# A change to a kernel

A Trainium2 kernel in Tile. Each change is traced through the code before it is run; then its result is given, and at the end why.

## The inputs

From the reference program:

~~~python
D_MODEL = 2048
BATCH = 1
SEQ = 256
DEPTH = 2
CHUNK = 64
N_MEM = 256
N_BRANCH = 4
BRANCH_WIDTH = D_MODEL // 4
HEAD_DIM = 128
N_HEADS = BRANCH_WIDTH // HEAD_DIM
IDX_HEADS = 8
IDX_DIM = 64
TOPK_MAX = 256
Q_BLOCK = 128
ROPE_BASE = 10000.0
EPS = 1e-6
W = BRANCH_WIDTH
SPLIT_SIZES = (W, W, W, W, IDX_HEADS * IDX_DIM, IDX_DIM, IDX_HEADS,
               W, W, W, W,
               W, W, W, W,
               W, W,
               N_BRANCH * D_MODEL)
IN_WIDTH = sum(SPLIT_SIZES)
DEPTH_2 = 1
MLA_HEADS = 8
Q_LORA = 512
KV_LORA = 512
QK_NOPE = 128
QK_ROPE = 64
V_DIM = 128
ROPE_THETA = 10000.0
DIL_HEADS = 8
DIL_DIM = 128
DIL_PATTERNS = ((128, 1), (512, 4), (2048, 16))
DIL_BLOCK = 64
N_BRANCH_2 = 2
D_FF = -(-8 * D_MODEL // (3 * 256)) * 256
RMS_EPS = 1e-6
NEG_INF = -1e30
D_IN = Q_LORA + KV_LORA + QK_ROPE + 3 * DIL_HEADS * DIL_DIM + N_BRANCH_2 * D_MODEL
_drawn_inputs = setup_inputs
def setup_inputs(seed=0):
    out = dict(first_inputs(seed))
    for name, value in second_inputs(seed + 1).items():
        if name != "x":
            out[name + "_2"] = value
    return out
def setup_inputs(seed=0):
    import zlib
    import numpy as np
    out = dict(_drawn_inputs(seed))
    spreads = {}
    factors = {'qk_norm_g': 8.0,
     'ret_norm_g': 4.703,
     'hgrn_norm_g': 5.03,
     'g_mix_2': 4.705,
     'b_gate_2': 8.0,
     'g_cq_2': 8.0,
     'g_ckv_2': 8.0,
     'g_q_nope_2': 8.0,
     'g_q_rope_2': 8.0,
     'g_k_nope_2': 8.0,
     'g_k_rope_2': 8.0,
     'g_q_dil_2': 8.0,
     'g_k_dil_2': 8.0,
     'g_ffn_2': 8.0}
    for name, (base, spread) in spreads.items():
        noise = np.random.default_rng([zlib.crc32(name.encode()), seed]).standard_normal(out[name].shape)
        drawn = base * np.exp(spread * noise) if base else spread * noise
        out[name] = jnp.asarray(drawn.astype(out[name].dtype))
    for name, factor in factors.items():
        out[name] = (out[name] * factor).astype(out[name].dtype)
    return out
~~~

## The kernel

This version passes the check below. Parts that the changes do not touch are left out, as marked.

~~~python
from contextlib import ExitStack
import numpy as np
import concourse.bass as bass
import concourse.tile as tile
from concourse import mybir
from concourse._compat import with_exitstack
F32 = mybir.dt.float32
F32R = mybir.dt.float32r
U8 = mybir.dt.uint8
AF = mybir.ActivationFunctionType
ALU = mybir.AluOpType
# ... lines 12 to 17 stand in the diff
DFF = 5632
EPS = 1e-6
NEG = -3.0e38
MASKED = -1.0e30
_COLS = {}
_n = 0
# ... lines 24 to 31 stand in the diff
NCOLS = _n
C_ID, C_ONE, C_END0 = 0, 128, 256
# ... lines 34 to 40 stand in the diff
    pe, dve, act, pool = nc.tensor, nc.vector, nc.scalar, nc.gpsimd
    def opn(stack, name, bufs=1, **kw):
        return stack.enter_context(tc.tile_pool(name=name, bufs=bufs, **kw))
    cp = opn(ctx, "cp")
    wp = opn(ctx, "wp")
    pm = opn(ctx, "pm", space=PSUM)
    pa = opn(ctx, "pa", space=PSUM)
    ah = cp.tile([P, KT, T], F32R, name="ah")
    al = cp.tile([P, KT, T], F32R, name="al")
    col = cp.tile([P, NCOLS], F32, name="col")
    cst = cp.tile([P, C_END0], F32, name="cst")
    rs = cp.tile([P, T], F32, name="rs")
    rc = cp.tile([P, 2], F32, name="rc")
    ssum = cp.tile([P, 2, T], F32, name="ssum")
    eps = cp.tile([P, 2], F32, name="eps")
    ident = cst[:, C_ID:C_ID + P]
    ones = cst[:, C_ONE:C_ONE + P]
    def cs(name, i=0):
        o, _ = _COLS[name]
        return col[:, o + i:o + i + 1]
    pool.dma_start(col, cols)
    pool.dma_start(cst, const1[:, :C_END0])
# ... lines 63 to 71 stand in the diff
        state["i"] += 1
        w = staged(wall[i, :, s * 1024:(s + 1) * 1024])
        for j in range(2):
            h = wp.tile([P, 512], F32R, name="wh", tag="wh", bufs=5)
            l = wp.tile([P, 512], F32R, name="wl", tag="wl", bufs=5)
            part = w[:, j * 512:(j + 1) * 512]
            with tc.high_priority():
                act.copy(h, part)
                dve.tensor_sub(l, part, h.bitcast(F32))
            yield h, l
# ... lines 82 to 94 left out
    def ntile(o, sh, sl, kt=KT, k0=0):
        for k in range(kt):
            h, l = units.get()
            mm3(o, h, l, sh[:, k0 + k], sl[:, k0 + k], k == 0, k == kt - 1)
    def stream_pair(sh, sl, kt=KT, n=2):
        ps = pm.tile([P, 2, T], F32, name="ps", tag="ps", bufs=4)
# ... lines 101 to 118 stand in the diff
    def bc(ap, n):
        return ap.unsqueeze(1).to_broadcast([P, n, T])
    def take_x(x, k0, g):
        for i in range(2):
            k = k0 + i
            act.activation(ah[:, k], x[:, i], AF.Identity, scale=cs(g, k))
            dve.scalar_tensor_tensor(al[:, k], x[:, i], cs(g, k), ah[:, k].bitcast(F32), ALU.mult, ALU.subtract)
    def add_sq(tp, x, k0):
        sq = tp.tile([P, 2, T], F32, name="xsq", tag="sh", bufs=2)
        act.activation(sq, x, AF.Square)
        if k0 == 0:
            pool.tensor_copy(ssum, sq)
        else:
            pool.tensor_tensor(ssum, ssum, sq, ALU.add)
    def x_scales():
        o = abank()
        for i in range(2):
# ... lines 136 to 167 stand in the diff
        s = tp.tile([P, 2, T], F32, name="zsig", tag="sh", bufs=3)
        act.activation(s, z, AF.Sigmoid)
        pool.tensor_tensor(z, z, s, ALU.mult)
        return z
    def split_to(h, l, src):
        act.copy(h, src)
        dve.tensor_sub(l, src, h.bitcast(F32))
    def flat(ap):
        return ap.rearrange("p a t -> p (a t)")
    def transposes(tp, p0, p1, a, full):
        o = abank([P, 4, P])
        pe.transpose(o[:, 0], p0[:, a, 0:P], ident)
        pe.transpose(o[:, 1], p1[:, a, 0:P], ident)
        n = 2
        if full:
            pe.transpose(o[:, 2], p0[:, a, P:2 * P], ident)
            n = 3
        pe.transpose(o[:, n], p1[:, a, P:2 * P], ident)
        n += 1
        pt = tp.tile([P, 4, P], F32, name="pt", tag="A", bufs=3)
        act.copy(pt[:, :n], o[:, :n])
        return pt
    def values(o, v0, v1, pt, full):
        pe.matmul(o, v0, pt[:, 0:2].rearrange("p a t -> p (a t)"), start=True, stop=False)
        if full:
# ... lines 193 to 214 stand in the diff
        return p
    b1 = ExitStack()
    c1 = opn(b1, "c1")
# ... lines 218 to 226 left out
    mk = c1.tile([P, 4, T], F32, name="mk")
    mv = c1.tile([P, 2, 512], F32, name="mv")
# ... lines 229 to 238 left out
    act.activation(lbw[:, 1:3], lbw[:, 1:3], AF.Exp)
    dve.tensor_tensor(lbw[:, 0], lbw[:, 1], lbw[:, 2], ALU.add)
    dve.reciprocal(lbw[:, 0], lbw[:, 0])
    dve.tensor_tensor(lbw[:, 1], lbw[:, 1], lbw[:, 0], ALU.mult)
    dve.tensor_tensor(lbw[:, 2], lbw[:, 2], lbw[:, 0], ALU.mult)
    dve.tensor_tensor(lbw[:, 2], lbw[:, 1], lbw[:, 2], ALU.add)
    dve.tensor_tensor(lbw[:, 4], lbw[:, 1], lbw[:, 1], ALU.subtract)
    dve.tensor_tensor(lbw[:, 5], lbw[:, 2], lbw[:, 1], ALU.subtract)
    dve.tensor_scalar(lbw[:, 6:8], lbw[:, 4:6], -1.0, 1.0, ALU.mult, ALU.add)
# ... lines 248 to 270 stand in the diff
        C = tp.tile([P, 2, T], F32, name="C", tag="kp", bufs=2)
        dve.tensor_tensor(C, ps, bc(rs, 2), ALU.mult)
        act.activation(C, C, AF.Sigmoid)
        for a in range(2):
            dve.tensor_scalar(C[:, a], C[:, a], lbw[:, 6 + l, hd + a:hd + a + 1], lbw[:, 4 + l, hd + a:hd + a + 1],
                              ALU.mult, ALU.add)
        kR = tp.tile([P, 4, T], F32, name="kR", tag="kq", bufs=3)
        kk, R = kR[:, 0:2], kR[:, 2:4]
        dve.tensor_scalar(kk, C, -1.0, 1.0, ALU.mult, ALU.add)
        pool.memset(R, 1.0)
        ps = stream_pair(ah, al)
# ... lines 282 to 284 left out
        A = tp.tile([P, 2, 3, P], F32, name="A", tag="A", bufs=3)
        o = abank([P, 2, 2, P])
        for a in range(2):
            for i in range(2):
                tt = slice(i * P, (i + 1) * P)
# ... lines 290 to 294 left out
        while half <= 128:
# ... lines 296 to 301 left out
            if half < 128:
# ... lines 303 to 307 left out
                for a in range(2):
                    for i in range(2):
                        tt = slice(i * P, (i + 1) * P)
                        pe.matmul(o[:, a, i], Tt[:, a, tt], Tt[:, a, tt], start=True, stop=True)
                for a in range(2):
                    dve.copy_predicated(A[:, a, 0:3:2], lm[:, lev].unsqueeze(1).to_broadcast([P, 2, P]), o[:, a])
            else:
                o = abank([P, 2, 2, P])
                for a in range(2):
                    pe.matmul(o[:, a, 0], Tt[:, a, 0:P], Tt[:, a, P:T], start=True, stop=True)
# ... lines 318 to 335 stand in the diff
        return v
    def retention(tp, l, p, v, br):
        hd = 2 * p
        kq = tp.tile([P, 4, T], F32, name="kq", tag="kq", bufs=3)
        for i in range(2):
            ps = stream_pair(ah, al)
            dve.tensor_tensor(kq[:, 2 * i:2 * i + 2], ps, bc(rs, 2), ALU.mult)
        sw = tp.tile([P, 4, T], F32, name="sw", tag="kq", bufs=3)
        pool.dma_start(sw[0:64], kq[64:128])
        pool.dma_start(sw[64:128], kq[0:64])
        pool.tensor_tensor(sw, sw, bc(sinT, 4), ALU.mult)
# ... lines 347 to 353 stand in the diff
            pe.matmul(o[:, 2], kq[:, a, P:T], kq[:, 2 + a, P:T], start=True, stop=True)
# ... lines 355 to 362 stand in the diff
        dve.tensor_tensor(kw, ps[:, 0], rs, ALU.mult)
        dve.tensor_copy(ki_t[0:64], kw[0:64])
        pool.dma_start(ki_b[64:128], kw[0:64])
        o = abank([P, 4, P])
        wi = tp.tile([P, 2, 8], F32, name="wi", tag="wi")
        for th in range(2):
            pe.transpose(o[:, th], kw[:, th * P:(th + 1) * P], ident)
# ... lines 370 to 375 left out
        for th in range(2):
            n = P * (th + 1)
            per = 512 // n
            sc = tp.tile([P, n], F32, name=f"sc{th}", tag=f"sc{th}")
            for h0 in range(0, 8, per):
# ... lines 381 to 386 left out
                for i in range(per):
# ... lines 388 to 390 left out
                    else:
                        dve.scalar_tensor_tensor(sc, rel[:, i], wi[:, th, h:h + 1], sc, ALU.mult, ALU.add)
            dve.memset(sc[0:64, n - 64:n], NEG)
            wk = tp.tile([P, n], F32, name=f"wk{th}", tag=f"wk{th}")
            for r in range(8):
                m8 = tp.tile([P, 8], F32, name="m8", tag="m8", bufs=2)
                src = sc if r == 0 else wk
                dve.max(m8, src)
                dve.match_replace(wk, m8, src, NEG)
            dve.tensor_tensor(wk, wk, sc, ALU.is_equal)
# ... lines 401 to 417 stand in the diff
            n = P * (th + 1)
            o = abank([P, 2, n])
            for a in range(2):
# ... lines 421 to 454 stand in the diff
        per = 16 // kt
        for j0 in range(0, KT, per):
            gts = []
            for j in range(j0, j0 + per, 2):
                ps = stream_pair(ah, al)
                g = lp.tile([P, 2, T], F32, name="gate", tag="gate", bufs=3)
                dve.tensor_tensor(g, ps, bc(rs, 2), ALU.mult)
                if bias0 is None:
# ... lines 463 to 491 left out
        tp = opn(s0, "x0")
# ... lines 493 to 499 left out
    for l in range(2):
# ... lines 501 to 505 left out
        with ExitStack() as ts:
# ... lines 507 to 516 left out
            br_a = branch_tiles("a")
            bias = index_bias(tp)
# ... lines 519 to 530 stand in the diff
            mg = [tp.tile([P, KT, T], F32R, name=f"mg{s}") for s in "hl"]
            gated(lp, br_m, 4, acc, False, fin=mg)
# ... lines 533 to 537 left out
    with ExitStack() as ls:
        lp = opn(ls, "lq")
        big = lp.tile([P, KT, T], F32, name="big")
        oa = [lp.tile([P, 8, T], F32R, name=f"oa{s}") for s in "hl"]
        ob = [lp.tile([P, 8, T], F32R, name=f"ob{s}") for s in "hl"]
        kn = big[:, 0:8]
        va = big[:, 8:16].rearrange("p (s a) t -> p s (a t)", s=2)
        with ExitStack() as ts:
# ... lines 546 to 553 stand in the diff
                for p in range(2):
                    ps = stream_pair(ah, al)
                    c = tp.tile([P, 2, T], F32, name="lat", tag="kp2", bufs=2)
                    dve.tensor_tensor(c, ps, bc(rs, 2), ALU.mult)
                    for a in range(2):
                        k = o0 + 2 * p + a
                        act.activation(ob[0][:, k], c[:, a], AF.Identity, scale=cs(gname, 2 * p + a))
                        dve.scalar_tensor_tensor(ob[1][:, k], c[:, a], cs(gname, 2 * p + a),
                                                 ob[0][:, k].bitcast(F32), ALU.mult, ALU.subtract)
                    if p == 0:
                        act.activation(ss, c, AF.Square)
                    else:
                        sq = tp.tile([P, 2, T], F32, name="lsq", tag="sh", bufs=3)
# ... lines 567 to 700 stand in the diff
            mg = [tp.tile([P, KT, T], F32R, name=f"mg2{s}") for s in "hl"]
            gated(lp, ob, 8, big, False, fin=mg, bias0=16)
            project(mg, tp, "g_ffn", xs[1], xs[2])
    with ExitStack() as ls:
# ... lines 705 to 707 left out
        for j in range(nf):
            ps = stream_pair(ah, al)
# ... lines 710 to 725 left out
for _name, _w in (
    ("a_q", 512), ("a_k", 512), ("a_v", 512), ("a_z", 512), ("a_qi", 512), ("a_ki", 64), ("a_wi", 8),
    ("b_q", 512), ("b_k", 512), ("b_v", 512), ("b_z", 512), ("c_f", 512), ("c_i", 512), ("c_q", 512), ("c_z", 512),
    ("m_q", 512), ("m_z", 512), ("gates", 4 * D),
# ... lines 730 to 732 left out
def _tiles(w):
    k, n = w.shape
    a = w.reshape(k // P, P, n // P, P).transpose(2, 0, 1, 3).reshape(-1, 16, P, P)
    return a.transpose(0, 2, 1, 3).reshape(-1, P, 2048)
# ... lines 737 to 748 stand in the diff
        def sec(name, p=None):
            o = _OFF[name]
            return w[:, o:o + 512] if p is None else w[:, o + 256 * p:o + 256 * (p + 1)]
        def gate(n):
            g0 = _OFF["gates"] + n * D
            wb = i["w_branch"][l, n]
            for j in range(0, KT, 4):
                out.append(_tiles(w[:, g0 + j * P:g0 + (j + 4) * P]))
                out.append(_tiles(wb[:, j * P:(j + 4) * P]))
        out.append(_wide(sec("c_i")))
        for p in range(2):
            out.extend(_tiles(sec(n, p)) for n in ("c_f", "c_q", "c_z"))
        out.append(_wide(sec("b_v")))
        for p in range(2):
            out.extend(_tiles(sec(n, p)) for n in ("b_k", "b_q", "b_z"))
        gate(2)
        kw = np.zeros((D, P), w.dtype)
# ... lines 766 to 777 stand in the diff
            mem(1)
        out.append(_tiles(i["w_out"][l]))
    w = i["w_in_2"][0]
    out.append(_tiles(w[:, 512:1024]))
# ... lines 782 to 798 stand in the diff
            out.append(_tiles(w[:, g0 + j * P:g0 + (j + 2) * P]))
            out.append(_tiles(wo[:, j * P:(j + 2) * P]))
    out.append(_tiles(i["w_o_2"][0]))
    gu = i["w_gate_up_2"][0].reshape(D, 2, DFF // P, P).transpose(0, 2, 1, 3).reshape(D, 2 * DFF)
    out.append(_tiles(gu))
    out.append(_tiles(i["w_down_2"][0]))
    return np.concatenate(out, 0)
def _columns(i):
    c = np.zeros((P, NCOLS), np.float32)
    def put(name, a):
        o, w = _COLS[name]
        c[:, o:o + w] = a
    for l in range(2):
        put(f"norm_g{l}", i["norm_g"][l].reshape(KT, P).T)
        put(f"qk_g{l}", i["qk_norm_g"][l].T)
        put(f"ret_g{l}", i["ret_norm_g"][l].T)
        put(f"hgrn_g{l}", i["hgrn_norm_g"][l].T)
        put(f"lb{l}", i["lb_logits"][l].T)
    put("g_mix", i["g_mix_2"][0].reshape(KT, P).T)
    put("g_ffn", i["g_ffn_2"][0].reshape(KT, P).T)
    put("b_gate", i["b_gate_2"][0].reshape(32, P).T)
    put("g_cq", i["g_cq_2"][0].reshape(4, P).T)
    put("g_ckv", i["g_ckv_2"][0].reshape(4, P).T)
# ... lines 822 to 828 stand in the diff
    ang = (np.arange(T, dtype=np.float32)[:, None] * inv[None, :]).astype(np.float64)
    c, s = np.cos(ang).T, np.sin(ang).T
    return np.concatenate([c, c], 0), np.concatenate([-s, s], 0)
def _constants():
    c1 = np.zeros((P, C_END1), np.float32)
    c1[:, C_ID:C_ID + P] = np.eye(P)
    c1[:, C_ONE:C_ONE + P] = 1.0
    cos, sin = _rope(128)
    c1[:, C_COS:C_COS + T] = cos
    c1[:, C_SIN:C_SIN + T] = sin
    t = np.arange(T)
    seen = (t[:, None] // 64) <= (t[None, :] // 64)
    for h in range(4):
        g = np.log1p(-(2.0 ** (-5.0 - h)))
        m = np.where(seen, np.exp(g * np.abs(t[:, None] - t[None, :])), 0.0) * 128.0 ** -0.5
        o = C_RET + h * 384
# ... lines 845 to 856 stand in the diff
        h = 1 << i
        lm[:, i] = (s // (2 * h) == u // (2 * h)) & (s % (2 * h) < h) & (u % (2 * h) >= h)
    d = np.abs(t[:, None] - t[None, :])
    cnt = (d <= 64).astype(np.float64)
    for dil in (4, 16):
        cnt += (d % dil == 0) & (d // dil <= 64)
    lc = np.where(cnt > 0, np.log(np.maximum(cnt, 1.0)), 0.0)
    b = np.stack([np.where(cnt > 0, lc - 2.0 ** -(h + 1.0) * d, MASKED) for h in range(8)])
    b = b.reshape(4, 2, 2, P, T).transpose(3, 0, 2, 1, 4).astype(np.float32)
    return c1, c2, lm, np.ascontiguousarray(b)
def kernel(**inputs):
# ... lines 868 to 870 left out
    c1, c2, lm, db = _constants()
# ... lines 872 to 885 left out
        nc.dram_tensor(n, a.shape, mybir.dt.from_np(a.dtype), kind="ExternalInput").ap() for n, a in arrays.items()
# ... lines 887 to 893 left out
~~~

## The check

Each version is built for the chip and then run in the instruction-level simulator with its race detector on. The run must end, and the outputs must be finite and agree with the reference within bounds. A version can fail by a data race, a semaphore race, a deadlock, NaN or inf, wrong values, a read of memory that it has not written, or a refusal by the build. The simulator fills memory that was never written with NaN and refuses most reads of bytes that still belong to an earlier tile. Tile gives a tile its slot at its first write; tiles of one tag take their slots in the order in which the code first writes them, while other ready work may be reordered; a deadlock over slots is found when the kernel is built.

## Change 1, to the kernel above

~~~diff
--- before.py
+++ after.py
@@ -12,6 +12,7 @@
 AX = mybir.AxisListType
 PSUM = bass.MemoryType.PSUM
 P = 128
+HS = 128.0 ** -0.5
 T = 256
 D = 2048
 KT = D // P
@@ -24,8 +25,8 @@
 for _name, _w in (
     ("norm_g0", 16), ("norm_g1", 16), ("qk_g0", 4), ("qk_g1", 4), ("ret_g0", 4), ("ret_g1", 4),
     ("hgrn_g0", 4), ("hgrn_g1", 4), ("lb0", 4), ("lb1", 4), ("g_mix", 16), ("b_gate", 32),
-    ("g_cq", 4), ("g_ckv", 4), ("g_qn", 1), ("g_kn", 1), ("g_qr", 1), ("g_kr", 1), ("g_qd", 1),
-    ("g_kd", 1), ("g_ffn", 16),
+    ("g_cq", 4), ("g_ckv", 4), ("g_qn", 1), ("g_kn", 1), ("g_qr", 64), ("g_kr", 64),
+    ("g_qd", 1), ("g_kd", 1), ("g_ffn", 16),
 ):
     _COLS[_name] = (_n, _w)
     _n += _w
@@ -34,7 +35,7 @@
 C_COS, C_SIN = 256, 512
 C_RET = 768
 C_END1 = C_RET + 4 * 384
-C2_COS, C2_SIN, C2_M64, C2_SWAP, C_END2 = 0, 256, 512, 640, 768
+C2_COS, C2_SIN, C_END2 = 0, 128, 256
 @with_exitstack
 def hybrid_kernel(ctx, tc, xt, memt, wall, cols, const1, const2, lmask, dilb, out):
     nc = tc.nc
@@ -63,9 +64,9 @@
     pool.memset(eps[:, 0:1], EPS)
     pool.memset(eps[:, 1:2], EPS * 128.0)
     state = {"i": 0}
-    def staged(src):
+    def staged(src, n=1024):
         w = wp.tile([P, 1024], F32, name="w", tag="w", bufs=5)
-        nc.sync.dma_start(w, src)
+        nc.sync.dma_start(w[:, :n], src)
         return w
     def parts():
         i, s = divmod(state["i"], 2)
@@ -101,18 +102,20 @@
         for i in range(n):
             ntile(ps[:, i], sh, sl, kt)
         return ps
-    def stream_v(sh, sl, kt=KT):
-        pss = [pm.tile([P, 512], F32, name="ps", tag="ps", bufs=4) for _ in range(2)]
+    def wide(sh, sl, kt=KT, n=1):
+        pss = [[pm.tile([P, 512], F32, name="ps", tag="ps", bufs=4) for _ in range(2)] for _ in range(n)]
         assert not units.left
-        k = 0
-        for _ in range(kt // 2):
-            for hh, ll in parts():
+        left = []
+        for k in range(kt):
+            for g in range(n):
+                if not left:
+                    left = list(parts())
+                hh, ll = left.pop(0)
                 for th in range(2):
                     tt = slice(th * P, (th + 1) * P)
-                    pe.matmul(pss[th], sh[:, k, tt], hh, start=k == 0, stop=False)
-                    pe.matmul(pss[th], sh[:, k, tt], ll, start=False, stop=False)
-                    pe.matmul(pss[th], sl[:, k, tt], hh, start=False, stop=k == kt - 1)
-                k += 1
+                    pe.matmul(pss[g][th], sh[:, k, tt], hh, start=k == 0, stop=False)
+                    pe.matmul(pss[g][th], sh[:, k, tt], ll, start=False, stop=False)
+                    pe.matmul(pss[g][th], sl[:, k, tt], hh, start=False, stop=k == kt - 1)
         return pss
     def abank(shape=None):
         return pa.tile(shape or [P, 2, T], F32, name="pa", tag="pa", bufs=4)
@@ -136,32 +139,42 @@
             pe.matmul(o[:, 0], ones, ssum[:, i], start=i == 0, stop=i == 1)
         act.activation(rs, o[:, 0], AF.Sqrt, scale=1.0 / D, bias=eps[:, 0:1])
         dve.reciprocal(rs, rs)
+        token_scale(rc, ssum, D)
+    def token_scale(dst, ss, n):
         q = abank([P, 4, P])
         for th in range(2):
             for i in range(2):
-                pe.matmul(q[:, th], ssum[:, i, th * P:(th + 1) * P], ones, start=i == 0, stop=i == 1)
-        act.activation(rc, q[:, 0:2, 0], AF.Sqrt, scale=1.0 / D, bias=eps[:, 0:1])
-        dve.reciprocal(rc, rc)
-    def row_scale(tp, src, name):
-        sq = tp.tile([P, 2, T], F32, name="sq_" + name, tag="sh", bufs=3)
-        act.activation(sq, src, AF.Square)
+                pe.matmul(q[:, th], ss[:, i, th * P:(th + 1) * P], ones, start=i == 0, stop=i == 1)
+        act.activation(dst, q[:, 0:2, 0], AF.Sqrt, scale=1.0 / n, bias=eps[:, 0:1])
+        dve.reciprocal(dst, dst)
+    def token_norm(tp, pss, nh, hd, name, scale=None):
+        ss = tp.tile([P, 2, nh], F32, name="ss_" + name, tag="ss", bufs=3)
+        for th in range(2):
+            sq = tp.tile([P, nh, hd], F32, name="sq_" + name, tag="sh", bufs=3)
+            src = pss[th].rearrange("p (h d) -> p h d", h=nh)
+            if scale is None:
+                act.activation(sq, src, AF.Square)
+            else:
+                act.activation(sq, src, AF.Square, scale=scale[:, th:th + 1])
+            dve.tensor_reduce(ss[:, th], sq, AX.X, ALU.add)
+        act.activation(ss, ss, AF.Sqrt, scale=1.0 / hd, bias=eps[:, 0:1])
+        dve.reciprocal(ss, ss)
+        ns = []
+        for th in range(2):
+            if scale is not None:
+                dve.tensor_scalar(ss[:, th], ss[:, th], scale[:, th:th + 1], None, ALU.mult)
+            n = tp.tile([P, nh, hd], F32, name="n_" + name, tag="vn", bufs=3)
+            src = pss[th].rearrange("p (h d) -> p h d", h=nh)
+            dve.tensor_tensor(n, src, ss[:, th].unsqueeze(2).to_broadcast([P, nh, hd]), ALU.mult)
+            ns.append(n)
+        return ns
+    def turned(ns, c0):
         o = abank()
-        pe.matmul(o.rearrange("p a t -> p (a t)"), ones, sq.rearrange("p a t -> p (a t)"), start=True, stop=True)
-        r = tp.tile([P, 2, T], F32, name="r_" + name, tag="rstd", bufs=2)
-        act.activation(r, o, AF.Sqrt, scale=1.0 / 128, bias=eps[:, 0:1])
-        dve.reciprocal(r, r)
-        return r
-    def col_scale(tp, src, name):
-        sq = tp.tile([P, 2, T], F32, name="sq_" + name, tag="sh", bufs=3)
-        act.activation(sq, src, AF.Square)
-        o = abank([P, 4, P])
         for a in range(2):
             for th in range(2):
-                pe.matmul(o[:, 2 * a + th], sq[:, a, th * P:(th + 1) * P], ones, start=True, stop=True)
-        r = tp.tile([P, 4], F32, name="c_" + name, tag="cscale", bufs=2)
-        act.activation(r, o[:, :, 0], AF.Sqrt, bias=eps[:, 1:2])
-        dve.reciprocal(r, r)
-        return r
+                src = ns[th].rearrange("p h d -> p (h d)")[:, c0 + a * P:c0 + (a + 1) * P]
+                pe.transpose(o[:, a, th * P:(th + 1) * P], src, ident)
+        return o
     def silu_z(tp, ps):
         z = tp.tile([P, 2, T], F32, name="z", tag="z", bufs=2)
         dve.tensor_tensor(z, ps, bc(rs, 2), ALU.mult)
@@ -193,22 +206,15 @@
             pe.matmul(o, v1, pt[:, 2:4].rearrange("p a t -> p (a t)"), start=False, stop=True)
         else:
             pe.matmul(o[:, P:2 * P], v1, pt[:, 2], start=False, stop=True)
-    def softmax_rows(tp, lg, n, name, scale=None, cst_scale=None):
+    def softmax_rows(tp, lg, n, name, cst_scale=None):
         nm = tp.tile([P, 2], F32, name="nm", tag="nm", bufs=4)
         su = tp.tile([P, 2], F32, name="su", tag="su", bufs=4)
         dve.tensor_reduce(nm, lg, AX.X, ALU.max, negate=True)
         p = tp.tile([P, 2, n], F32, name="p_" + name, tag="prob", bufs=3)
-        if scale is not None:
-            dve.tensor_tensor(nm, nm, scale, ALU.mult)
-        elif cst_scale is not None:
+        if cst_scale is not None:
             dve.tensor_scalar(nm, nm, cst_scale, None, ALU.mult)
         for a in range(2):
-            sc = 1.0
-            if scale is not None:
-                sc = scale[:, a:a + 1]
-            elif cst_scale is not None:
-                sc = cst_scale
-            act.activation(p[:, a], lg[:, a], AF.Exp, bias=nm[:, a:a + 1], scale=sc, accum_out=su[:, a:a + 1])
+            act.activation(p[:, a], lg[:, a], AF.Exp, bias=nm[:, a:a + 1], scale=cst_scale or 1.0, accum_out=su[:, a:a + 1])
         dve.reciprocal(su, su)
         for a in range(2):
             dve.tensor_scalar(p[:, a], p[:, a], su[:, a:a + 1], None, ALU.mult)
@@ -248,23 +254,23 @@
     def mem_kv(l, stack):
         with ExitStack() as ms:
             tp = opn(ms, f"mem{l}")
-            for c in range(4):
-                w = staged(memt[:, c * 4:(c + 1) * 4].rearrange("p k t -> p (k t)"))
-                for k in range(0, 4, 2):
-                    src = w[:, k * T:(k + 2) * T].rearrange("p (k t) -> p k t", t=T)
-                    act.copy(ah[:, c * 4 + k:c * 4 + k + 2], src)
-                    dve.tensor_sub(al[:, c * 4 + k:c * 4 + k + 2], src, ah[:, c * 4 + k:c * 4 + k + 2].bitcast(F32))
+            def take(c, n):
+                w = staged(memt[:, c:c + n].rearrange("p k t -> p (k t)"), n * T)
+                src = w[:, :n * T].rearrange("p (k t) -> p k t", t=T)
+                act.copy(ah[:, c:c + n], src)
+                dve.tensor_sub(al[:, c:c + n], src, ah[:, c:c + n].bitcast(F32))
+            c = 0
+            for n in (1, 1, 2, 2, 2, 2, 2, 2, 2):
+                take(c, n)
+                c += n
             gg = tp.tile([P, 1], F32, name="gg")
             dve.tensor_tensor(gg, cs(f"qk_g{l}", 2), cs(f"qk_g{l}", 3), ALU.mult)
+            ks, vs = wide(ah, al, n=2)
+            for th in range(2):
+                act.copy(mv[:, th], vs[th])
+            ns = token_norm(tp, ks, 4, P, "mk")
             for p in range(2):
-                ps = stream_pair(ah, al)
-                raw = tp.tile([P, 2, T], F32, name="mraw", tag="mraw", bufs=2)
-                act.copy(raw, ps)
-                r = row_scale(tp, raw, "mk")
-                dve.scalar_tensor_tensor(flat(mk[:, 2 * p:2 * p + 2]), flat(raw), gg, flat(r), ALU.mult, ALU.mult)
-            pss = stream_v(ah, al)
-            for th in range(2):
-                act.copy(mv[:, th], pss[th])
+                act.activation(mk[:, 2 * p:2 * p + 2], turned(ns, 2 * p * P), AF.Identity, scale=gg)
     def hgrn(tp, l, p, v, br):
         hd = 2 * p
         ps = stream_pair(ah, al)
@@ -318,18 +324,29 @@
                 act.copy(A[:, :, 1], o[:, :, 0])
             half *= 2
             lev += 1
-        y = abank()
-        for a in range(2):
-            values(y[:, a], v[:, 0, (hd + a) * P:(hd + a + 1) * P], v[:, 1, (hd + a) * P:(hd + a + 1) * P], A[:, a], False)
-        normed_branch(tp, y, [cs(f"hgrn_g{l}", hd + a) for a in range(2)], z, br, p)
-    def normed_branch(tp, y, g, z, br, p):
-        r = row_scale(tp, y, "y")
-        for a in range(2):
-            dve.scalar_tensor_tensor(r[:, a], y[:, a], g[a], r[:, a], ALU.mult, ALU.mult)
-        dve.tensor_tensor(r, r, z, ALU.mult)
+        normed_branch(tp, v, [A[:, 0], A[:, 1]], hd, [cs(f"hgrn_g{l}", hd + a) for a in range(2)], z, br, p)
+    def normed_branch(tp, v, ws, hd, g, z, br, p):
+        y = abank([P, 4, P])
+        for a in range(2):
+            v0, v1 = (v[:, i, (hd + a) * P:(hd + a + 1) * P] for i in range(2))
+            pe.matmul(y[:, a], ws[a][:, 0], v0, start=True, stop=True)
+            pe.matmul(y[:, 2 + a], ws[a][:, 1], v0, start=True, stop=False)
+            pe.matmul(y[:, 2 + a], ws[a][:, 2], v1, start=False, stop=True)
+        sq = tp.tile([P, 4, P], F32, name="sq_y", tag="sh", bufs=3)
+        ss = tp.tile([P, 4], F32, name="ss_y", tag="ss", bufs=3)
+        act.activation(sq, y, AF.Square)
+        dve.tensor_reduce(ss, sq, AX.X, ALU.add)
+        act.activation(ss, ss, AF.Sqrt, scale=1.0 / P, bias=eps[:, 0:1])
+        dve.reciprocal(ss, ss)
+        n = tp.tile([P, 4, P], F32, name="n_y", tag="vn", bufs=3)
+        dve.tensor_tensor(n, y, ss.unsqueeze(2).to_broadcast([P, 4, P]), ALU.mult)
+        o = turned([n[:, 0:2], n[:, 2:4]], 0)
+        r = tp.tile([P, 2, T], F32, name="yz", tag="yz", bufs=2)
+        for a in range(2):
+            dve.scalar_tensor_tensor(r[:, a], o[:, a], g[a], z[:, a], ALU.mult, ALU.mult)
         split_to(br[0][:, 2 * p:2 * p + 2], br[1][:, 2 * p:2 * p + 2], r)
     def v_tile(tp, name):
-        pss = stream_v(ah, al)
+        pss, = wide(ah, al)
         v = tp.tile([P, 2, 512], F32, name=name, tag="v", bufs=2)
         for th in range(2):
             act.activation(v[:, th], pss[th], AF.Identity, scale=rc[:, th:th + 1])
@@ -347,7 +364,7 @@
         dve.tensor_tensor(kq, kq, bc(cosT, 4), ALU.mult)
         dve.tensor_tensor(kq, kq, sw, ALU.add)
         z = silu_z(tp, stream_pair(ah, al))
-        y = abank()
+        ws = []
         for a in range(2):
             o = abank([P, 4, P])
             pe.matmul(o[:, 0:2].rearrange("p a t -> p (a t)"), kq[:, a, 0:P], kq[:, 2 + a], start=True, stop=True)
@@ -355,8 +372,8 @@
             S = tp.tile([P, 3, P], F32, name="S", tag="A", bufs=3)
             dve.tensor_tensor(S.rearrange("p a t -> p (a t)"), o[:, 0:3].rearrange("p a t -> p (a t)"),
                               retM[:, hd + a], ALU.mult)
-            values(y[:, a], v[:, 0, (hd + a) * P:(hd + a + 1) * P], v[:, 1, (hd + a) * P:(hd + a + 1) * P], S, False)
-        normed_branch(tp, y, [cs(f"ret_g{l}", hd + a) for a in range(2)], z, br, p)
+            ws.append(S)
+        normed_branch(tp, v, ws, hd, [cs(f"ret_g{l}", hd + a) for a in range(2)], z, br, p)
     def index_bias(tp):
         ps = stream_pair(ah, al, n=1)
         kw = tp.tile([P, T], F32, name="kw", tag="kw")
@@ -401,17 +418,12 @@
             dve.tensor_scalar(wk, wk, MASKED, None, ALU.mult)
             biases.append(wk)
         return biases
-    def sparse(tp, l, p, v, bias, gg, br):
+    def sparse(tp, l, p, v, bias, ks, qs, gg, br):
         hd = 2 * p
-        ps = stream_pair(ah, al)
         kp = tp.tile([P, 2, T], F32, name="ak", tag="kp", bufs=2)
-        dve.tensor_tensor(kp, ps, bc(rs, 2), ALU.mult)
-        r = row_scale(tp, kp, "ak")
-        dve.scalar_tensor_tensor(flat(kp), flat(kp), gg, flat(r), ALU.mult, ALU.mult)
-        ps = stream_pair(ah, al)
+        act.activation(kp, turned(ks, hd * P), AF.Identity, scale=gg)
         q = tp.tile([P, 2, T], F32, name="aq", tag="qp", bufs=2)
-        dve.tensor_tensor(q, ps, bc(rs, 2), ALU.mult)
-        c = col_scale(tp, q, "aq")
+        act.copy(q, turned(qs, hd * P))
         z = silu_z(tp, stream_pair(ah, al))
         probs = []
         for th in range(2):
@@ -421,34 +433,31 @@
                 pe.matmul(o[:, a], q[:, a, th * P:(th + 1) * P], kp[:, a, 0:n], start=True, stop=True)
             lg = tp.tile([P, 2, n], F32, name=f"lg{th}", tag="prob", bufs=3)
             for a in range(2):
-                dve.scalar_tensor_tensor(lg[:, a], o[:, a], c[:, 2 * a + th:2 * a + th + 1], bias[th], ALU.mult, ALU.add)
+                dve.scalar_tensor_tensor(lg[:, a], o[:, a], HS, bias[th], ALU.mult, ALU.add)
             probs.append(softmax_rows(tp, lg, n, f"a{th}"))
         y = abank()
         for a in range(2):
             pt = transposes(tp, probs[0], probs[1], a, False)
             values(y[:, a], v[:, 0, (hd + a) * P:(hd + a + 1) * P], v[:, 1, (hd + a) * P:(hd + a + 1) * P], pt, False)
-        yz = tp.tile([P, 2, T], F32, name="yz", tag="rstd", bufs=2)
+        yz = tp.tile([P, 2, T], F32, name="yz", tag="yz", bufs=2)
         dve.tensor_tensor(yz, y, z, ALU.mult)
         split_to(br[0][:, 2 * p:2 * p + 2], br[1][:, 2 * p:2 * p + 2], yz)
-    def memory(tp, l, p, br):
+    def memory(tp, l, p, qs, br):
         hd = 2 * p
+        q = tp.tile([P, 2, T], F32, name="mq", tag="qp", bufs=2)
+        act.copy(q, turned(qs, hd * P))
         z = silu_z(tp, stream_pair(ah, al))
-        ps = stream_pair(ah, al)
-        q = tp.tile([P, 2, T], F32, name="mq", tag="qp", bufs=2)
-        dve.tensor_tensor(q, ps, bc(rs, 2), ALU.mult)
-        c = col_scale(tp, q, "mq")
-        cv = c.rearrange("p (a th) -> p th a", th=2)
         probs = []
         for th in range(2):
             o = abank()
             for a in range(2):
                 pe.matmul(o[:, a], q[:, a, th * P:(th + 1) * P], mk[:, hd + a], start=True, stop=True)
-            probs.append(softmax_rows(tp, o, T, f"m{th}", scale=cv[:, th]))
+            probs.append(softmax_rows(tp, o, T, f"m{th}", cst_scale=HS))
         y = abank()
         for a in range(2):
             pt = transposes(tp, probs[0], probs[1], a, True)
             values(y[:, a], mv[:, 0, (hd + a) * P:(hd + a + 1) * P], mv[:, 1, (hd + a) * P:(hd + a + 1) * P], pt, True)
-        yz = tp.tile([P, 2, T], F32, name="yz", tag="rstd", bufs=2)
+        yz = tp.tile([P, 2, T], F32, name="yz", tag="yz", bufs=2)
         dve.tensor_tensor(yz, y, z, ALU.mult)
         split_to(br[0][:, 2 * p:2 * p + 2], br[1][:, 2 * p:2 * p + 2], yz)
     def gated(lp, br, kt, acc, first, fin=None, bias0=None):
@@ -519,12 +528,15 @@
             v = v_tile(tp, "av")
             gg = tp.tile([P, 1], F32, name="gga")
             dve.tensor_tensor(gg, cs(f"qk_g{l}", 0), cs(f"qk_g{l}", 1), ALU.mult)
+            ks = token_norm(tp, wide(ah, al)[0], 4, P, "ak", rc)
+            qs = token_norm(tp, wide(ah, al)[0], 4, P, "aq", rc)
             for p in range(2):
-                sparse(tp, l, p, v, bias, gg, br_a)
+                sparse(tp, l, p, v, bias, ks, qs, gg, br_a)
             gated(lp, br_b, 4, acc, False)
             br_m = branch_tiles("m")
+            qs = token_norm(tp, wide(ah, al)[0], 4, P, "mq", rc)
             for p in range(2):
-                memory(tp, l, p, br_m)
+                memory(tp, l, p, qs, br_m)
             gated(lp, br_a, 4, acc, False)
         with ExitStack() as ts:
             tp = opn(ts, f"u{l}")
@@ -546,8 +558,8 @@
             tp = opn(ts, "t2")
             tab2 = tp.tile([P, C_END2], F32, name="tab2")
             pool.dma_start(tab2, const2)
-            cos2, sin2 = tab2[:, 0:T], tab2[:, T:2 * T]
-            mean64, swap = tab2[:, C2_M64:C2_M64 + P], tab2[:, C2_SWAP:C2_SWAP + P]
+            cos2 = tab2[:, 0:128].rearrange("p (th d) -> p th d", th=2)
+            sin2 = tab2[:, 128:256].rearrange("p (th d) -> p th d", th=2)
             MS = (128.0 + 64.0) ** -0.5
             def latent(o0, gname):
                 ss = tp.tile([P, 2, T], F32, name="lss", tag="lss", bufs=2)
@@ -567,134 +579,110 @@
                         act.activation(sq, c, AF.Square)
                         pool.tensor_tensor(ss, ss, sq, ALU.add)
                 return ss
-            def latent_row(ss):
-                o = abank()
-                for i in range(2):
-                    pe.matmul(o[:, 0], ones, ss[:, i], start=i == 0, stop=i == 1)
-                r = tp.tile([P, T], F32, name="lr", tag="lr", bufs=2)
-                act.activation(r, o[:, 0], AF.Sqrt, scale=1.0 / 512, bias=eps[:, 0:1])
-                dve.reciprocal(r, r)
-                return r
-            def rope2(dst, src):
-                o = abank()
-                pe.matmul(o[:, 0], swap, src, start=True, stop=True)
-                t = tp.tile([P, T], F32, name="rp", tag="rp", bufs=2)
-                dve.tensor_tensor(t, o[:, 0], sin2, ALU.mult)
-                pool.tensor_tensor(dst, src, cos2, ALU.mult)
-                dve.tensor_tensor(dst, dst, t, ALU.add)
+            def rope2(ns, nh, g, name):
+                outs = []
+                gv = col[:, _COLS[g][0]:_COLS[g][0] + 64].unsqueeze(1).to_broadcast([P, nh, 64])
+                for th, x in enumerate(ns):
+                    dve.tensor_tensor(x, x, gv, ALU.mult)
+                    o = tp.tile([P, nh, 64], F32, name="ro_" + name, tag="vn", bufs=3)
+                    for i in range(2):
+                        h0, h1 = slice(32 * i, 32 * i + 32), slice(32 - 32 * i, 64 - 32 * i)
+                        sv = sin2[:, th, h0].unsqueeze(1).to_broadcast([P, nh, 32])
+                        dve.tensor_tensor(o[:, :, h0], x[:, :, h1], sv, ALU.mult)
+                    dve.tensor_tensor(x, x, cos2[:, th].unsqueeze(1).to_broadcast([P, nh, 64]), ALU.mult)
+                    dve.tensor_tensor(o, o, x, ALU.add)
+                    outs.append(o)
+                return outs
             skv = latent(0, "g_ckv")
-            rkv = latent_row(skv)
-            q = abank([P, 4, P])
-            for th in range(2):
-                for i in range(2):
-                    pe.matmul(q[:, th], skv[:, i, th * P:(th + 1) * P], ones, start=i == 0, stop=i == 1)
             rkc = tp.tile([P, 2], F32, name="rkc")
-            act.activation(rkc, q[:, 0:2, 0], AF.Sqrt, scale=1.0 / 512, bias=eps[:, 0:1])
-            dve.reciprocal(rkc, rkc)
+            token_scale(rkc, skv, 512)
             ps = stream_pair(ah, al, n=1)
             kr = tp.tile([P, T], F32, name="kr")
             dve.tensor_tensor(kr, ps[:, 0], rs, ALU.mult)
-            sq = tp.tile([P, T], F32, name="krsq", tag="rq", bufs=2)
-            act.activation(sq, kr, AF.Square)
+            o = abank([P, 4, P])
+            for th in range(2):
+                pe.transpose(o[:, th], kr[:, th * P:(th + 1) * P], ident)
+            kr2 = rope2(token_norm(tp, [o[:, 0], o[:, 1]], 2, 64, "kr"), 2, "g_kr", "kr")
             o = abank()
-            pe.matmul(o[:, 0], mean64, sq, start=True, stop=True)
-            r = tp.tile([P, T], F32, name="krr", tag="rr", bufs=2)
-            act.activation(r, o[:, 0], AF.Sqrt, bias=eps[:, 0:1])
-            dve.reciprocal(r, r)
-            dve.scalar_tensor_tensor(kr, kr, cs("g_kr"), r, ALU.mult, ALU.mult)
-            krr = tp.tile([P, T], F32, name="krrot")
-            rope2(krr, kr)
+            for th in range(2):
+                pe.transpose(o[:, 0, th * P:(th + 1) * P], kr2[th].rearrange("p h d -> p (h d)"), ident)
             kr_h = tp.tile([P, 2, T], F32, name="kr_h")
             pool.memset(kr_h, 0.0)
-            pool.tensor_copy(kr_h[0:64, 0], krr[0:64])
-            pool.tensor_copy(kr_h[64:128, 1], krr[64:128])
+            dve.tensor_copy(kr_h[0:64, 0], o[0:64, 0])
+            dve.tensor_copy(kr_h[64:128, 1], o[64:128, 0])
             scq = latent(4, "g_cq")
-            rq = latent_row(scq)
+            rqc = tp.tile([P, 2], F32, name="rqc")
+            token_scale(rqc, scq, 512)
             gn = tp.tile([P, 2], F32, name="gn")
             dve.tensor_tensor(gn[:, 0:1], cs("g_qn"), cs("g_kn"), ALU.mult)
             dve.tensor_tensor(gn[:, 1:2], cs("g_qd"), cs("g_kd"), ALU.mult)
-            for p in range(4):
-                ps = stream_pair(ob[0], ob[1], 4)
-                k = kn[:, 2 * p:2 * p + 2]
-                dve.tensor_tensor(k, ps, bc(rkv, 2), ALU.mult)
-                r = row_scale(tp, k, "kn")
-                dve.scalar_tensor_tensor(flat(k), flat(k), gn[:, 0:1], flat(r), ALU.mult, ALU.mult)
+            for g in range(2):
+                ns = token_norm(tp, wide(ob[0], ob[1], 4)[0], 4, P, "kn", rkc)
+                for p in range(2):
+                    act.activation(kn[:, 4 * g + 2 * p:4 * g + 2 * p + 2], turned(ns, 2 * p * P), AF.Identity, scale=gn[:, 0:1])
             for hf in range(2):
-                pss = stream_v(ob[0], ob[1], 4)
+                pss, = wide(ob[0], ob[1], 4)
                 for th in range(2):
                     act.activation(va[:, th, hf * 512:(hf + 1) * 512], pss[th], AF.Identity, scale=rkc[:, th:th + 1])
             cqh, cql = ob[0][:, 4:8], ob[1][:, 4:8]
-            for p in range(4):
-                ps = stream_pair(cqh, cql, 4)
-                qn = tp.tile([P, 2, T], F32, name="qn", tag="qn", bufs=2)
-                dve.tensor_tensor(qn, ps, bc(rq, 2), ALU.mult)
-                r = row_scale(tp, qn, "qn")
-                dve.tensor_tensor(qn, qn, r, ALU.mult)
-                ps = stream_pair(cqh, cql, 4, n=1)
-                qr = tp.tile([P, T], F32, name="qr", tag="qr", bufs=2)
-                dve.tensor_tensor(qr, ps[:, 0], rq, ALU.mult)
-                sq = tp.tile([P, T], F32, name="qrsq", tag="rq", bufs=2)
-                act.activation(sq, qr, AF.Square)
-                o = abank()
-                pe.matmul(o[:, 0], mean64, sq, start=True, stop=True)
-                r = tp.tile([P, T], F32, name="qrr", tag="rr", bufs=2)
-                act.activation(r, o[:, 0], AF.Sqrt, bias=eps[:, 0:1])
-                dve.reciprocal(r, r)
-                dve.scalar_tensor_tensor(qr, qr, cs("g_qr"), r, ALU.mult, ALU.mult)
-                qrr = tp.tile([P, T], F32, name="qrrot", tag="qrrot", bufs=2)
-                rope2(qrr, qr)
-                probs = []
-                for th in range(2):
-                    tt = slice(th * P, (th + 1) * P)
-                    o = abank()
+            ns = rope2(token_norm(tp, wide(cqh, cql, 4)[0], 8, 64, "qr", rqc), 8, "g_qr", "qr")
+            qr = tp.tile([P, 4, T], F32, name="qr")
+            for g in range(2):
+                act.copy(qr[:, 2 * g:2 * g + 2], turned(ns, 2 * g * P))
+            for g in range(2):
+                ns = token_norm(tp, wide(cqh, cql, 4)[0], 4, P, "qn", rqc)
+                for p in range(2 * g, 2 * g + 2):
+                    qn = tp.tile([P, 2, T], F32, name="qn", tag="qn", bufs=2)
+                    act.copy(qn, turned(ns, 2 * (p - 2 * g) * P))
+                    probs = []
+                    for th in range(2):
+                        tt = slice(th * P, (th + 1) * P)
+                        o = abank()
+                        for a in range(2):
+                            pe.matmul(o[:, a], qn[:, a, tt], kn[:, 2 * p + a], start=True, stop=False)
+                            pe.matmul(o[:, a], qr[:, p, tt], kr_h[:, a], start=False, stop=True)
+                        probs.append(softmax_rows(tp, o, T, f"l{th}", cst_scale=MS))
+                    y = abank()
                     for a in range(2):
-                        pe.matmul(o[:, a], qn[:, a, tt], kn[:, 2 * p + a], start=True, stop=False)
-                        pe.matmul(o[:, a], qrr[:, tt], kr_h[:, a], start=False, stop=True)
-                    probs.append(softmax_rows(tp, o, T, f"l{th}", cst_scale=MS))
-                y = abank()
-                for a in range(2):
-                    hd = 2 * p + a
-                    pt = transposes(tp, probs[0], probs[1], a, True)
-                    values(y[:, a], va[:, 0, hd * P:(hd + 1) * P], va[:, 1, hd * P:(hd + 1) * P], pt, True)
-                yz = tp.tile([P, 2, T], F32, name="yz2", tag="rstd", bufs=2)
-                act.copy(yz, y)
-                split_to(oa[0][:, 2 * p:2 * p + 2], oa[1][:, 2 * p:2 * p + 2], yz)
+                        hd = 2 * p + a
+                        pt = transposes(tp, probs[0], probs[1], a, True)
+                        values(y[:, a], va[:, 0, hd * P:(hd + 1) * P], va[:, 1, hd * P:(hd + 1) * P], pt, True)
+                    yz = tp.tile([P, 2, T], F32, name="yz2", tag="yz", bufs=2)
+                    act.copy(yz, y)
+                    split_to(oa[0][:, 2 * p:2 * p + 2], oa[1][:, 2 * p:2 * p + 2], yz)
             kd = tp.tile([P, 8, T], F32, name="kd")
             vd = tp.tile([P, 2, 1024], F32, name="vd")
-            for p in range(4):
-                ps = stream_pair(ah, al)
-                k = kd[:, 2 * p:2 * p + 2]
-                dve.tensor_tensor(k, ps, bc(rs, 2), ALU.mult)
-                r = row_scale(tp, k, "kd")
-                dve.scalar_tensor_tensor(flat(k), flat(k), gn[:, 1:2], flat(r), ALU.mult, ALU.mult)
+            for g in range(2):
+                ns = token_norm(tp, wide(ah, al)[0], 4, P, "kd", rc)
+                for p in range(2):
+                    act.activation(kd[:, 4 * g + 2 * p:4 * g + 2 * p + 2], turned(ns, 2 * p * P), AF.Identity, scale=gn[:, 1:2])
             for hf in range(2):
-                pss = stream_v(ah, al)
+                pss, = wide(ah, al)
                 for th in range(2):
                     act.activation(vd[:, th, hf * 512:(hf + 1) * 512], pss[th], AF.Identity, scale=rc[:, th:th + 1])
-            for p in range(4):
-                ps = stream_pair(ah, al)
-                q = tp.tile([P, 2, T], F32, name="dq", tag="qn", bufs=2)
-                dve.tensor_tensor(q, ps, bc(rs, 2), ALU.mult)
-                c = col_scale(tp, q, "dq")
-                probs = []
-                for th in range(2):
-                    bt = tp.tile([P, 2, T], F32, name="bt", tag="bt", bufs=3)
-                    nc.sync.dma_start(bt, dilb[:, p, th])
-                    o = abank()
-                    lg = tp.tile([P, 2, T], F32, name="dlg", tag="prob", bufs=3)
+            for g in range(2):
+                ns = token_norm(tp, wide(ah, al)[0], 4, P, "dq", rc)
+                for p in range(2 * g, 2 * g + 2):
+                    q = tp.tile([P, 2, T], F32, name="dq", tag="qn", bufs=2)
+                    act.copy(q, turned(ns, 2 * (p - 2 * g) * P))
+                    probs = []
+                    for th in range(2):
+                        bt = tp.tile([P, 2, T], F32, name="bt", tag="bt", bufs=3)
+                        nc.sync.dma_start(bt, dilb[:, p, th])
+                        o = abank()
+                        lg = tp.tile([P, 2, T], F32, name="dlg", tag="prob", bufs=3)
+                        for a in range(2):
+                            pe.matmul(o[:, a], q[:, a, th * P:(th + 1) * P], kd[:, 2 * p + a], start=True, stop=True)
+                        dve.scalar_tensor_tensor(flat(lg), flat(o), HS, flat(bt), ALU.mult, ALU.add)
+                        probs.append(softmax_rows(tp, lg, T, f"d{th}"))
+                    y = abank()
                     for a in range(2):
-                        pe.matmul(o[:, a], q[:, a, th * P:(th + 1) * P], kd[:, 2 * p + a], start=True, stop=True)
-                    for a in range(2):
-                        dve.scalar_tensor_tensor(lg[:, a], o[:, a], c[:, 2 * a + th:2 * a + th + 1], bt[:, a], ALU.mult, ALU.add)
-                    probs.append(softmax_rows(tp, lg, T, f"d{th}"))
-                y = abank()
-                for a in range(2):
-                    hd = 2 * p + a
-                    pt = transposes(tp, probs[0], probs[1], a, True)
-                    values(y[:, a], vd[:, 0, hd * P:(hd + 1) * P], vd[:, 1, hd * P:(hd + 1) * P], pt, True)
-                yz = tp.tile([P, 2, T], F32, name="yz3", tag="rstd", bufs=2)
-                act.copy(yz, y)
-                split_to(ob[0][:, 2 * p:2 * p + 2], ob[1][:, 2 * p:2 * p + 2], yz)
+                        hd = 2 * p + a
+                        pt = transposes(tp, probs[0], probs[1], a, True)
+                        values(y[:, a], vd[:, 0, hd * P:(hd + 1) * P], vd[:, 1, hd * P:(hd + 1) * P], pt, True)
+                    yz = tp.tile([P, 2, T], F32, name="yz3", tag="yz", bufs=2)
+                    act.copy(yz, y)
+                    split_to(ob[0][:, 2 * p:2 * p + 2], ob[1][:, 2 * p:2 * p + 2], yz)
             gated(lp, oa, 8, big, True, bias0=0)
         with ExitStack() as ts:
             tp = opn(ts, "u2")
@@ -737,12 +725,13 @@
 def _wide(w):
     k = w.shape[0]
     return w.reshape(k // 512, 4, P, 512).transpose(0, 2, 1, 3).reshape(-1, P, 2048)
+def _wide2(w):
+    return w.reshape(-1, 2, P, 1024).transpose(0, 2, 1, 3).reshape(-1, P, 2048)
 def _pieces(i):
     out = []
     def mem(l):
         w = i["w_mem_kv"][l]
-        out.append(_tiles(w[:, :512]))
-        out.append(_wide(w[:, 512:]))
+        out.append(_wide2(w))
     mem(0)
     for l in range(2):
         w = i["w_in"][l]
@@ -766,12 +755,11 @@
         kw[:, :72] = w[:, _OFF["a_ki"]:_OFF["a_ki"] + 72]
         out.append(_tiles(kw))
         out.append(_tiles(sec("a_qi")))
-        out.append(_wide(sec("a_v")))
-        for p in range(2):
-            out.extend(_tiles(sec(n, p)) for n in ("a_k", "a_q", "a_z"))
+        out.extend(_wide(sec(n)) for n in ("a_v", "a_k", "a_q"))
+        out.append(_tiles(sec("a_z")))
         gate(1)
-        for p in range(2):
-            out.extend(_tiles(sec(n, p)) for n in ("m_z", "m_q"))
+        out.append(_wide(sec("m_q")))
+        out.append(_tiles(sec("m_z")))
         gate(0)
         gate(3)
         if l == 0:
@@ -782,17 +770,12 @@
     out.append(_tiles(np.concatenate([w[:, 1024:1088], w[:, 1024:1088]], 1)))
     out.append(_tiles(w[:, 0:512]))
     kv = i["w_ukv_2"][0].reshape(512, 8, 256)
-    out.append(_tiles(kv[:, :, :128].reshape(512, 1024)))
-    vv = kv[:, :, 128:].reshape(512, 1024)
-    out.append(_wide(vv[:, :512]))
-    out.append(_wide(vv[:, 512:]))
-    uq = i["w_uq_2"][0].reshape(512, 4, 2, 192)
-    uq = np.concatenate([uq[..., :128].reshape(512, 4, 256), uq[..., 128:].reshape(512, 4, 128)], 2)
-    out.append(_tiles(uq.reshape(512, 1536)))
-    out.append(_tiles(w[:, 2112:3136]))
-    out.append(_wide(w[:, 3136:3648]))
-    out.append(_wide(w[:, 3648:4160]))
-    out.append(_tiles(w[:, 1088:2112]))
+    uq = i["w_uq_2"][0].reshape(512, 8, 192)
+    for a in (kv[..., :128], kv[..., 128:], uq[..., 128:], uq[..., :128]):
+        a = a.reshape(512, -1)
+        out.extend(_wide(a[:, c:c + 512]) for c in range(0, a.shape[1], 512))
+    for o in (2112, 2624, 3136, 3648, 1088, 1600):
+        out.append(_wide(w[:, o:o + 512]))
     for n, wo in ((0, i["w_o_mla_2"][0]), (1, i["w_o_dil_2"][0])):
         g0 = 4160 + n * D
         for j in range(0, KT, 2):
@@ -822,7 +805,7 @@
     for name, src in (("g_qn", "g_q_nope_2"), ("g_kn", "g_k_nope_2"), ("g_qd", "g_q_dil_2"), ("g_kd", "g_k_dil_2")):
         put(name, i[src][0][:, None])
     for name, src in (("g_qr", "g_q_rope_2"), ("g_kr", "g_k_rope_2")):
-        put(name, np.tile(i[src][0], 2)[:, None])
+        put(name, np.broadcast_to(i[src][0], (P, 64)))
     return c
 def _rope(dim):
     inv = np.float32(10000.0) ** (-np.arange(0, dim, 2, dtype=np.float32) / np.float32(dim))
@@ -845,12 +828,7 @@
         c1[:, o:o + 256] = m[:P]
         c1[:, o + 256:o + 384] = m[P:, P:]
     cos, sin = _rope(64)
-    c2 = np.zeros((P, C_END2), np.float32)
-    c2[:, :T] = np.concatenate([cos, cos], 0)
-    c2[:, T:2 * T] = np.concatenate([sin, sin], 0)
-    c2[:, C2_M64:C2_M64 + P] = np.kron(np.eye(2), np.ones((64, 64))) / 64
-    f = np.arange(P)
-    c2[f ^ 32, C2_SWAP + f] = 1.0
+    c2 = np.concatenate([a.T.reshape(2, P, 64).transpose(1, 0, 2).reshape(P, 128) for a in (cos, sin)], 1).astype(np.float32)
     lm = np.zeros((P, 7, P), np.float32)
     s, u = np.arange(P)[:, None], np.arange(P)[None, :]
     for i in range(7):
~~~

### Trace

1. Inventory, in diff order.
 - `HS` is added; `g_qr`/`g_kr` columns grow from 1 to 64; `const2` shrinks to 256 columns.
 - `staged` takes a width, so its DMA may fill only part of tag `w`.
 - `stream_v` becomes `wide`, with n pairs of `ps` banks.
 - `row_scale`/`col_scale` give way to `token_scale`, `token_norm` (tags `ss`, `sh`, `vn`) and `turned` (tag `pa`).
 - `softmax_rows` loses its tensor scale.
 - `mem_kv` uses variable loads and `wide(n=2)`.
 - `normed_branch` computes y with tokens on partitions.
 - `sparse` and `memory` receive normalized token tiles.
 - The second layer's rope, latent scales, q/k norms and loops are rewritten.
 - Host: `_wide2`, weight order, rope table, broadcast columns.

2. `staged`: does anything read the unwritten tail of `w`? `take` reads `w[:, :n * T]` with n of 1 or 2, so 256 or 512 columns, exactly what the DMA wrote. The weight path keeps n=1024. The n list sums to 1+1+7*2 = 16 = KT. Closed by the matching `n * T`.

3. `wide(n=2)` in `mem_kv`: four `ps` tiles at 2 KiB each against `bufs=4`. With `pa` at four, that is 8 banks, all of PSUM. Weight order: `_wide2` reshapes 2048x1024 to (8, 2, P, 1024), giving 8 pieces of two k rows. One `parts()` call yields two 512-column halves, consumed as g=0 then g=1 of the same k. First trip k=0: columns 0..511 to ks, 512..1023 to vs. Last trip k=15 ends with `stop=k == kt - 1`. The count is 32 halves, 16 calls, 8 pieces. Each group has its own bank, so one group's start flag clears no other group's bits (the Trainium skill's PSUM page makes clearing per bank and quadrant). Closed.

4. `wide(n=1)`: `left` is filled at k=0 and k=2 and so on, with two halves each. `_wide` packs four k rows per piece, so 16 rows take 4 pieces. For kt=4, one piece. `left` ends empty in both. Closed.

5. `token_norm` operands: Square reads PSUM on ScalarE, tensor_reduce reads SBUF on VectorE, and the multiply takes one PSUM input and one SBUF broadcast; only one tensor input comes from PSUM, as the PSUM page of the Trainium skill requires. `ss` is written for both th before the Sqrt. In the scaled form, Square(scale*x) and then ss*scale gives the norm of the scaled row. Values agree.

6. `normed_branch`: y quarters are [a for th=0, a for th=1]; `ws[a][:, 0]` is rows 0..127 by tokens 0..127, `[:, 1]` and `[:, 2]` are for tokens 128..255 from v0 and v1. This is the old `values` product with operands exchanged. Interleaved groups in one bank: `y[:, 2+a]` starts, then stops before the next a starts, so no open group loses its bits. One `vn` tile is used per call. Closed.

7. Slots of `vn`: every writer uses `tag="vn", bufs=3` in `tp`. In branch a:
 `ks = token_norm(tp, wide(ah, al)[0], 4, P, "ak", rc)`
 `qs = token_norm(tp, wide(ah, al)[0], 4, P, "aq", rc)`
 `for p in range(2): sparse(tp, l, p, v, bias, ks, qs, gg, br_a)`
 First writes in order: ks[0], ks[1], qs[0], qs[1]. Once the earlier branch tiles are gone, three slots hold ks[0], ks[1], qs[0]. Can qs[1] obtain a slot? It needs one of the three released, and a release follows the last accessor. `sparse` at p=0 reads `turned(ks, 0)`; at p=1 it reads `turned(ks, 256)` and `turned(qs, 256)`. So none of the three is released before the p=1 transposes.

8. Could the p=1 transposes of ks be moved ahead, to free ks[0]? They write a `pa` tile from `abank()`. First writes of `pa` in code order from p=0: turned(ks) tile; turned(qs) tile; logits tile for th=0; more; then p=1's turned(ks) tile. The turned(qs) tile may get its first write from qs[0] (a=0, th=0), but th=1 reads qs[1]. So `act.copy(q, turned(qs, hd * P))` cannot run. The logits tile's first write is `pe.matmul(o[:, a], q[:, a, ...], kp...)`, which needs q. Tiles of one tag take slots in code order, so p=1's turned(ks) tile cannot pass it.

9. The cycle: qs[1] waits for ks[0]'s release; that waits for p=1's transposes; those wait behind p=0's logits tile; that waits for q; q waits for qs[1]. Do different names help? No: `n_ak` and `n_aq` share tag `vn`. Does `pa` having four slots help? No, the block is the order of first writes, not a shortage.

10. The other `vn` users. `memory`: only qs, two tiles, fits. `rope2`: inputs x0, x1 plus o0 fill three; o1 waits for x0, whose last reader is `dve.tensor_tensor(o, o, x, ALU.add)` of th=0, which needs nothing from o1; fits. The g loops for kn, qn, kd, dq: g=1's second tile waits for g=0's first, whose readers all precede in `pa` order; fits. So four at once occurs only in branch a.

11. Rope and tables, briefly: `_rope(64)` gives sine rows -s then s, and `o[:, :, h0] = x[:, :, h1] * sin` matches that. `const2` is reshaped to [P, th, 64] per half, 256 columns, equal to C_END2. `kr_h` is now written by VectorE from PSUM, which GpSimd could not read. All legal.

12. Weighing: arithmetic, layouts and operands checked above hold. Against them stands a cycle over `vn` that exists on every schedule, in layer 0's branch a, independent of timing. A cycle over slots is met when the kernel is built, before any value is computed. The forecast is a deadlock at the `n_aq` tile of th=1.

Verdict before the run: it deadlocks (chance of passing: 4 in 100).

### Result

The version deadlocked.

~~~text
DeadlockException: Deadlock detected!
Tile n_aq_5458 (needed by I-5459, InstTensorTensor from kernel.py::168) is waiting for a slot of tag 'vn' of pool 't0' (bufs=3); all of that tag's slots are held by n_ak_5262, n_ak_5265, n_aq_5455.
Tile ps_7690 (needed by I-7701, InstMatmult from kernel.py::93) is waiting for a slot of tag 'ps' (without tag= or offset=, a tile's tag is its name) of pool 'pm' (bufs=4); all of that tag's slots are held by ps_5268, ps_7292, ps_7293, ps_7492.
Tile z_7629 (needed by I-7630, InstTensorTensor from kernel.py::180) is waiting for a slot of tag 'z' (without tag= or offset=, a tile's tag is its name) of pool 't0' (bufs=2); all of that tag's slots are held by z_5611, z_5818.
Tile wh_7765 (needed by I-7767, InstTensorCopy from kernel.py::80) is waiting for a slot of tag 'wh' (without tag= or offset=, a tile's tag is its name) of pool 'wp' (bufs=5); all of that tag's slots are held by wh_7693, wh_7697, wh_7727, wh_7731, wh_7761.
Tile w_7984 (needed by I-7985, InstDMACopy from kernel.py::69) is waiting for a slot of tag 'w' (without tag= or offset=, a tile's tag is its name) of pool 'wp' (bufs=5); all of that tag's slots are held by w_7759, w_7793, w_7882, w_7916, w_7950.
If the tiles on a line above must be live at the same time, raise bufs= for their tag or give some of them another tag.
  line 867, in kernel: with tile.TileContext(nc) as tc:
~~~

## Trying a fix

Steps 7 to 9 found it: n_aq_5458 is qs[1]; holders n_ak_5262, n_ak_5265 and n_aq_5455 are ks[0], ks[1], qs[0]. The ps, z, wh and w lines are likely queued behind it. Turning both key pairs before qs frees ks without a fourth slot.

~~~diff
--- before.py
+++ after.py
@@ -419,8 +419,6 @@
             biases.append(wk)
         return biases
-    def sparse(tp, l, p, v, bias, ks, qs, gg, br):
+    def sparse(tp, l, p, v, bias, kp, qs, br):
         hd = 2 * p
-        kp = tp.tile([P, 2, T], F32, name="ak", tag="kp", bufs=2)
-        act.activation(kp, turned(ks, hd * P), AF.Identity, scale=gg)
         q = tp.tile([P, 2, T], F32, name="aq", tag="qp", bufs=2)
         act.copy(q, turned(qs, hd * P))
@@ -530,7 +528,12 @@
             dve.tensor_tensor(gg, cs(f"qk_g{l}", 0), cs(f"qk_g{l}", 1), ALU.mult)
             ks = token_norm(tp, wide(ah, al)[0], 4, P, "ak", rc)
+            kps = []
+            for p in range(2):
+                kp = tp.tile([P, 2, T], F32, name="ak", tag="kp", bufs=2)
+                act.activation(kp, turned(ks, 2 * p * P), AF.Identity, scale=gg)
+                kps.append(kp)
             qs = token_norm(tp, wide(ah, al)[0], 4, P, "aq", rc)
             for p in range(2):
-                sparse(tp, l, p, v, bias, ks, qs, gg, br_a)
+                sparse(tp, l, p, v, bias, kps[p], qs, br_a)
             gated(lp, br_b, 4, acc, False)
             br_m = branch_tiles("m")
~~~

Every reader of ks now precedes the first write of qs[0], so at most three vn tiles are needed together. The two kp tiles live through both sparse calls and fill exactly the two slots of tag kp, with no later printed user in that pool. Weight order and SBUF total stay the same. What remains is a fault that the build stop hid, in host layout or values; the printed layouts recount correctly. Chance of passing: 85 in 100.

The patched version passed the check.

The pass confirms that turning both key pairs before the q norm removes the slot cycle and keeps the outputs within bounds; the patched version was not run on a chip. It cures the fault at its source. What it gives up is small: both `kp` tiles are made before the first `sparse` call, so that tag has no spare slot when that call begins. The sentence before the run that the two tiles live through both calls is wrong: `kps[0]` is last read by the logits of p=0, and only `kps[1]` stays live until the logits of p=1. No other printed call site needs the same mending.

## Why change 1 failed

The deciding rule is that a slot returns only after its tile's last reader, while tiles of one tag are first written in code order. Both parts come from the stated check and the release order traced above. Before the change, `sparse` made its key and query tiles pair by pair inside each call, on the separate tags `kp` and `qp`, so nothing normalized for both pairs had to wait in a shared tag.

On a chip. The build stops while the instructions are being ordered, so no program exists and nothing reaches a chip.

The trace in hindsight. The forecast was right, and steps 7 to 9 decided it.

Step 10 is incomplete: its list under "The other `vn` users" omits `normed_branch`, whose `n_y` is also on `vn`, one tile per call, which step 6 had counted, and the `mk` norm in `mem_kv`, which puts two tiles on `vn` in a pool of its own. Its reasoning about `rope2` is right, and its conclusion that only branch a needs four at once holds.

The result agrees with step 8: the build found no way out by moving the p=1 transposes ahead. Steps 2 to 6 and 11 concern values and operands; the patched version's pass covers the same lines in the simulator.

To carry over. When a change makes a helper return tiles from one shared tag, count the tiles that must be live together at each call site, and check that some holder's last reader can run before the next first write of that tag.
